# A change to a kernel

A Trainium2 kernel in Tile. Each change is traced through the code before it is run; then its result is given, and at the end why.

## The inputs

From the reference program:

~~~python
D_MODEL = 1024
BATCH = 1
SEQ = 512
DEPTH = 1
HEAD_DIM = 64
SSD_HEADS = 16
SSD_GROUPS = 2
SSD_STATE = 128
SSD_CONV = 4
SSD_CHUNK = 128
SSD_WIDTH = SSD_HEADS * HEAD_DIM
SSD_BC_WIDTH = SSD_GROUPS * SSD_STATE
SSD_XBC_WIDTH = SSD_WIDTH + 2 * SSD_BC_WIDTH
FOX_HEADS = 16
FOX_WIDTH = FOX_HEADS * HEAD_DIM
Q_BLOCK = 128
MIX_WIDTH = SSD_WIDTH + FOX_WIDTH
D_FF = 2816
FFN_CONV = 3
NORM_EPS = 1e-6
Z_END = SSD_WIDTH
XBC_END = Z_END + SSD_XBC_WIDTH
DT_END = XBC_END + SSD_HEADS
Q_END = DT_END + FOX_WIDTH
K_END = Q_END + FOX_WIDTH
V_END = K_END + FOX_WIDTH
IN_COLS = V_END + FOX_HEADS
kernel_name = 'hybrid_ssd_fox_convffn_layer'
_drawn_inputs = setup_inputs
def setup_inputs(seed: int = 0) -> dict:
    key = jax.random.key(seed)
    ks = jax.random.split(key, 20)
    L = DEPTH
    def nrm(k, shape, scale):
        return jax.random.normal(k, shape, jnp.float32) * scale
    def gain(k, n):
        return 1.0 + 0.02 * jax.random.normal(k, (L, n), jnp.float32)
    dt = jnp.exp(jax.random.uniform(ks[5], (L, SSD_HEADS), jnp.float32, math.log(1e-3), math.log(1e-1)))
    dt_bias = dt + jnp.log(-jnp.expm1(-dt))
    return {
        'x': nrm(ks[0], (BATCH, SEQ, D_MODEL), 1.0),
        'norm_mix_w': gain(ks[1], D_MODEL),
        'w_in': nrm(ks[2], (L, D_MODEL, IN_COLS), D_MODEL ** -0.5),
        'ssd_conv_w': nrm(ks[3], (L, SSD_CONV, SSD_XBC_WIDTH), SSD_CONV ** -0.5),
        'ssd_conv_b': nrm(ks[4], (L, SSD_XBC_WIDTH), 0.02),
        'ssd_dt_bias': dt_bias,
        'ssd_a_log': jnp.log(jax.random.uniform(ks[6], (L, SSD_HEADS), jnp.float32, 1.0, 16.0)),
        'ssd_d': 1.0 + 0.1 * jax.random.normal(ks[7], (L, SSD_HEADS), jnp.float32),
        'ssd_norm_w': gain(ks[8], SSD_WIDTH),
        'fox_f_bias': jax.random.uniform(ks[9], (L, FOX_HEADS), jnp.float32, 2.0, 5.0),
        'fox_q_norm_w': gain(ks[10], HEAD_DIM),
        'fox_k_norm_w': gain(ks[11], HEAD_DIM),
        'w_out': nrm(ks[12], (L, MIX_WIDTH, D_MODEL), MIX_WIDTH ** -0.5),
        'norm_ffn_w': gain(ks[13], D_MODEL),
        'w_up': nrm(ks[14], (L, D_MODEL, 2 * D_FF), D_MODEL ** -0.5),
        'ffn_conv_w': nrm(ks[15], (L, FFN_CONV, 2 * D_FF), FFN_CONV ** -0.5),
        'ffn_conv_b': nrm(ks[16], (L, 2 * D_FF), 0.02),
        'w_down': nrm(ks[17], (L, D_FF, D_MODEL), D_FF ** -0.5),
    }
def setup_inputs(seed=0):
    import zlib
    import numpy as np
    out = dict(_drawn_inputs(seed))
    spreads = {}
    factors = {'norm_mix_w': 2.676,
     'ssd_conv_b': 3.407,
     'ssd_norm_w': 4.867,
     'fox_q_norm_w': 8.0,
     'fox_k_norm_w': 8.0,
     'norm_ffn_w': 4.27,
     'ffn_conv_b': 4.466,
     'ssd_d': 22.612}
    for name, (base, spread) in spreads.items():
        noise = np.random.default_rng([zlib.crc32(name.encode()), seed]).standard_normal(out[name].shape)
        drawn = base * np.exp(spread * noise) if base else spread * noise
        out[name] = jnp.asarray(drawn.astype(out[name].dtype))
    for name, factor in factors.items():
        out[name] = (out[name] * factor).astype(out[name].dtype)
    return out
~~~

## The kernel

This version passes the check below.

~~~python
from contextlib import ExitStack
import concourse.bass as bass
import concourse.tile as tile
from concourse import mybir
from concourse._compat import with_exitstack
from concourse.masks import make_identity
F32 = mybir.dt.float32
F32R = mybir.dt.float32r
AF = mybir.ActivationFunctionType
ALU = mybir.AluOpType
AX = mybir.AxisListType
PSUM = bass.MemoryType.PSUM
P = 128
SEQ = 512
D = 1024
NK = D // P
NTB = SEQ // P
EPS = 1e-6
NEG = -1e30
SSD_HEADS = 16
GROUPS = 2
HPG = SSD_HEADS // GROUPS
FOX_GROUPS = 4
FOX_HPG = 4
HD = 64
D_FF = 2816
NFF = D_FF // P
AHEAD = 2000
WARM = 8
ACT_SQ = (1, 3, 5, 7)
LOW_PART = {
    "feat": "pddddddddp",
    "o0": "dp",
    "o2": "dp",
    "o4": "pd",
    "o5": "pd",
    "o7": "pd",
    "qk1": "dppd",
    "qk2": "pppd",
    "qk3": "dddd",
    "v0": "dd",
    "v1": "pd",
    "v2": "pd",
    "v3": "dd",
    "z1": "pdpd",
}
C_MIX, C_SCW, C_SCB, C_FCW, C_FCB, C_QW, C_KW, C_END = 0, 8, 56, 68, 200, 244, 245, 246
@with_exitstack
def tile_hybrid_layer(
    ctx: ExitStack,
    tc: tile.TileContext,
    x: bass.AP,
    xT: bass.AP,
    wdtf: bass.AP,
    wz: bass.AP,
    wxbc: bass.AP,
    wqkv: bass.AP,
    wout: bass.AP,
    wup: bass.AP,
    wdown: bass.AP,
    pcol: bass.AP,
    norm_ffn_w: bass.AP,
    pdtf: bass.AP,
    ftri: bass.AP,
    ssd_norm_w: bass.AP,
    ssd_d: bass.AP,
    out: bass.AP,
):
    nc = tc.nc
    act, dve, pool, pe = nc.scalar, nc.vector, nc.gpsimd, nc.tensor
    cp = ctx.enter_context(tc.tile_pool(name="cp", bufs=1))
    wp = ctx.enter_context(tc.tile_pool(name="wp", bufs=2))
    pg = ctx.enter_context(tc.tile_pool(name="pg", bufs=3, space=PSUM))
    pm = ctx.enter_context(tc.tile_pool(name="pm", bufs=4, space=PSUM))
    po = ctx.enter_context(tc.tile_pool(name="po", bufs=1, space=PSUM))
    dp = ctx.enter_context(tc.tile_pool(name="dp", bufs=1, space=bass.MemoryType.DRAM))
    cs_d = dp.tile([P, P], F32, tag="cs_d", name="cs_d")
    cf_d = dp.tile([16, NTB, P], F32, tag="cf_d", name="cf_d")
    def raw(ap):
        return ap.bitcast(F32)
    taken = {}
    def low_part(key):
        order = LOW_PART.get(key, "p")
        n = taken.get(key, 0)
        taken[key] = n + 1
        return dve if order[n % len(order)] == "d" else pool
    def load_split(src, sub=None):
        r = wp.tile([P, 1024], F32, tag="wraw", name="wraw", bufs=5)
        nc.sync.dma_start(r, src)
        h = wp.tile([P, 1024], F32R, tag="wh", name="wh")
        l = wp.tile([P, 1024], F32R, tag="wl", name="wl")
        act.copy(h, r)
        (sub or dve).tensor_tensor(out=l, in0=r, in1=raw(h), op=ALU.subtract)
        return h, l
    def mm3(o, ah, al, bh, bl, start, stop, grouped=True):
        kw = {} if grouped else {"skip_group_check": True}
        pe.matmul(o, ah, bh, start=start, stop=False, **kw)
        pe.matmul(o, ah, bl, start=False, stop=False, **kw)
        pe.matmul(o, al, bh, start=False, stop=stop, **kw)
    def bank(name="g"):
        return pg.tile([P, 512], F32, tag="g", name=name)
    def mbank(name="m"):
        return pm.tile([P, 512], F32, tag="m", name=name)
    def rsqrt(dst, src, scale, shape):
        dve.tensor_scalar(out=dst, in0=src, scalar1=scale, scalar2=EPS, op0=ALU.mult, op1=ALU.add)
        pool.tensor_tensor(out=dst, in0=dst, in1=mhalf[:, 0 : shape], op=ALU.pow)
    pc = cp.tile([P, C_END], F32, tag="pc", name="pc")
    ident = cp.tile([P, P], F32, tag="ident", name="ident")
    make_identity(nc, ident)
    ones = cp.tile([P, P], F32, tag="ones", name="ones")
    dve.memset(ones, 1.0)
    mhalf = cp.tile([P, 16], F32, tag="mhalf", name="mhalf")
    dve.memset(mhalf, -0.5)
    warm = cp.tile([P, 16], F32, tag="warm", name="warm")
    act.copy(warm, mhalf)
    x2 = cp.tile([P, NTB, D], F32, tag="x2", name="x2")
    def token_scale(rr, bc, ss, diag_pool):
        rsqrt(rr, ss, 1.0 / D, NTB)
        dg = diag_pool.tile([P, NTB, P], F32, tag="diag", name="diag", bufs=1)
        dve.tensor_mul(
            dg, ident[:, None, :].broadcast_to([P, NTB, P]), rr[:, :, None].broadcast_to([P, NTB, P])
        )
        ps = mbank("rbc")
        pe.matmul(ps, ones, dg.rearrange("p a b -> p (a b)"), start=True, stop=True)
        act.copy(bc, ps)
    pxt = ctx.enter_context(tc.tile_pool(name="pxt", bufs=1))
    actx = ExitStack()
    pa = actx.enter_context(tc.tile_pool(name="pa", bufs=1))
    xh = pxt.tile([P, NK, SEQ], F32R, tag="xh", name="xh")
    xl = pxt.tile([P, NK, SEQ], F32R, tag="xl", name="xl")
    R = pa.tile([P, SEQ], F32, tag="R", name="R")
    r = cp.tile([P, NTB], F32, tag="r", name="r")
    rhalf = cp.tile([P, NTB], F32, tag="rhalf", name="rhalf")
    dsk = pa.tile([P, SSD_HEADS], F32, tag="dsk", name="dsk")
    tokS = pa.tile([P, 2, NTB, 32], F32, tag="tokS", name="tokS")
    nacs = pa.tile([P, NTB, SSD_HEADS], F32, tag="nacs", name="nacs")
    eacs = pa.tile([P, NTB, SSD_HEADS], F32, tag="eacs", name="eacs")
    px_ctx = ExitStack()
    px = px_ctx.enter_context(tc.tile_pool(name="px", bufs=1))
    first = [wp.tile([P, 1024], F32R, tag=t, name=t) for t in ("wh", "wl")]
    wdt = px.tile([P, NK, 64], F32R, tag="wdt", name="wdt")
    def load_x(k):
        xr = px.tile([P, SEQ], F32, tag="xr", name="xr", bufs=NK)
        nc.sync.dma_start(xr, xT[k])
        return xr
    def load_first(half):
        c = slice(half * 512, (half + 1) * 512)
        w = px.tile([P, 512], F32, tag="wr", name="wr", bufs=2)
        nc.sync.dma_start(w, wxbc[8][:, c])
        return c, w
    def split_first(c, w):
        act.copy(first[0][:, c], w)
        dve.tensor_tensor(out=first[1][:, c], in0=w, in1=raw(first[0][:, c]), op=ALU.subtract)
    def split_x(k, xr):
        w = pc[:, C_MIX + k : C_MIX + k + 1]
        act.activation(xh[:, k, :], xr, AF.Copy, scale=w)
        dve.scalar_tensor_tensor(
            out=xl[:, k, :], in0=xr, scalar=w, in1=raw(xh[:, k, :]), op0=ALU.mult, op1=ALU.subtract
        )
    def load_dt():
        w = px.tile([P, NK, 32], F32, tag="wdr", name="wdr")
        nc.sync.dma_start(w.rearrange("p k m -> p (k m)"), wdtf)
        act.copy(wdt[:, :, 0:32], w)
        pool.tensor_tensor(out=wdt[:, :, 32:64], in0=w, in1=raw(wdt[:, :, 0:32]), op=ALU.subtract)
    pdt, b0, spin = bank(), bank(), bank()
    for _ in range(WARM):
        pe.matmul(spin[:, :P], ones, ones, start=True, stop=True)
    load_dt()
    sqs = []
    for k in range(NK):
        xr = load_x(k)
        if k == 0:
            nc.sync.dma_start(pc[:, 0:NK], pcol[:, 0:NK])
        split_x(k, xr)
        sq = px.tile([P, SEQ], F32, tag="sq", name="sq", bufs=NK)
        if k in ACT_SQ:
            act.activation(sq, xr, AF.Square)
        else:
            pool.tensor_tensor(out=sq, in0=xr, in1=xr, op=ALU.mult)
        sqs.append(sq)
        if k in (1, 3):
            split_first(*load_first(k // 2))
    for k in range(NK):
        pe.matmul(pdt[:64, :], wdt[:, k, :], xh[:, k, :], start=k == 0, stop=False, skip_group_check=True)
        pe.matmul(pdt[:32, :], wdt[:, k, 0:32], xl[:, k, :], start=False, stop=k == NK - 1, skip_group_check=True)
        c = slice(k * P, (k + 1) * P)
        mm3(b0, first[0][:, c], first[1][:, c], xh[:, k, :], xl[:, k, :], k == 0, k == NK - 1)
    nc.sync.dma_start(pc[:, NK:], pcol[:, NK:])
    qw8 = cp.tile([P, 1], F32, tag="qw8", name="qw8")
    dve.tensor_scalar(out=qw8, in0=pc[:, C_QW : C_QW + 1], scalar1=HD**-0.5, scalar2=None, op0=ALU.mult)
    kw = pc[:, C_KW : C_KW + 1]
    half_w = cp.tile([P, C_FCW], F32, tag="half_w", name="half_w")
    dve.tensor_scalar(out=half_w, in0=pc[:, 0:C_FCW], scalar1=0.5, scalar2=None, op0=ALU.mult)
    def feature_tile(src, o=None):
        h, l = src if isinstance(src, tuple) else load_split(src, sub=low_part("feat"))
        o = bank() if o is None else o
        for k in range(NK):
            mm3(
                o, h[:, k * P : (k + 1) * P], l[:, k * P : (k + 1) * P], xh[:, k, :], xl[:, k, :],
                k == 0, k == NK - 1,
            )
        return o
    second = load_split(wxbc[10], sub=low_part("second"))
    for k in range(1, NK):
        dve.tensor_add(sqs[0], sqs[0], sqs[k])
    with tc.high_priority(AHEAD):
        for tb in range(NTB):
            pe.matmul(spin[:, tb : tb + 1], sqs[0][:, tb * P : (tb + 1) * P], ones[:, 0:1], start=True, stop=True)
        token_scale(r, R, spin[:, 0:NTB], px)
    dve.tensor_scalar(out=rhalf, in0=r, scalar1=0.5, scalar2=None, op0=ALU.mult)
    px_ctx.close()
    def out_proj(pairs, m, halves=(0, 1)):
        for half in halves:
            ws = [load_split(wout[pair, half], sub=low_part("o%d" % pairs[0])) for pair in pairs]
            for tb in range(NTB):
                s = slice(tb * P, (tb + 1) * P)
                o = bank("po")
                for n, (h, l) in enumerate(ws):
                    for j in range(2):
                        k = 2 * n + j
                        c = slice(j * 512, (j + 1) * 512)
                        mm3(o, m[k][0][:, s], m[k][1][:, s], h[:, c], l[:, c], k == 0, k == 2 * len(pairs) - 1)
                dst = x2[:, tb, half * 512 : (half + 1) * 512]
                dve.tensor_add(dst, o, dst)
    pss_ctx = ExitStack()
    pss = pss_ctx.enter_context(tc.tile_pool(name="pss", bufs=1, reuse_waits="tile"))
    def tmp(tag, name):
        return pss.tile([P, 512], F32, tag=tag, name=name, bufs=4 if tag == "t" else 2)
    def dt_f():
        v = cp.tile([P, 3], F32, tag="v", name="v")
        nc.sync.dma_start(v, pdtf)
        carry = pss.tile([P, P], F32, tag="yt", name="carry", bufs=2)
        nc.sync.dma_start(carry, ftri)
        sgn = v[:, 0:1]
        sb = cp.tile([P, 1], F32, tag="sb", name="sb")
        dve.tensor_mul(sb, sgn, v[:, 1:2])
        mv = cp.tile([P, 1], F32, tag="mv", name="mv")
        act.activation(mv, v[:, 2:3], AF.Exp)
        dve.tensor_scalar(out=mv, in0=mv, scalar1=-1.0, scalar2=None, op0=ALU.mult)
        def pdtile(name):
            tags = {"u": "y", "e": "y", "den": "state", "q": "yt", "ser": "xdt", "ad": "state", "cs": "xdt"}
            return tmp(tags[name], name)[:, :P]
        u = pdtile("u")
        e = pdtile("e")
        for c in range(NTB):
            s, rows = slice(c * P, (c + 1) * P), slice(c * 32, (c + 1) * 32)
            act.copy(u[rows], pdt[32:64, s])
            dve.tensor_add(u[rows], pdt[0:32, s], u[rows])
            dve.tensor_mul(u[rows], u[rows], R[rows, s])
        dve.tensor_scalar(out=u, in0=u, scalar1=sgn, scalar2=sb, op0=ALU.mult, op1=ALU.add)
        dve.scalar_tensor_tensor(out=e, in0=u, scalar=-1.0, in1=u, op0=ALU.mult, op1=ALU.min)
        act.activation(e, e, AF.Exp)
        den = pdtile("den")
        dve.tensor_scalar(out=den, in0=e, scalar1=2.0, scalar2=None, op0=ALU.add)
        dve.reciprocal(den, den)
        dve.tensor_mul(e, e, den)
        q = pdtile("q")
        dve.tensor_mul(q, e, e)
        ser = pdtile("ser")
        dve.tensor_scalar(out=ser, in0=q, scalar1=1.0 / 17, scalar2=None, op0=ALU.mult)
        for n in (15, 13, 11, 9, 7, 5, 3):
            dve.scalar_tensor_tensor(out=ser, in0=ser, scalar=1.0 / n, in1=q, op0=ALU.add, op1=ALU.mult)
        dve.scalar_tensor_tensor(out=ser, in0=ser, scalar=1.0, in1=e, op0=ALU.add, op1=ALU.mult)
        dve.tensor_scalar(out=u, in0=u, scalar1=0.0, scalar2=None, op0=ALU.max)
        dve.scalar_tensor_tensor(out=ser, in0=ser, scalar=2.0, in1=u, op0=ALU.mult, op1=ALU.add)
        ad = pdtile("ad")
        dve.tensor_scalar(out=ad, in0=ser, scalar1=mv, scalar2=None, op0=ALU.mult)
        cs = pdtile("cs")
        dve.tensor_tensor_scan(out=cs, data0=ones, data1=ad, initial=0.0, op0=ALU.mult, op1=ALU.add)
        pt = mbank("pt")
        pe.matmul(pt[:, 256:257], carry, cs[:, P - 1 : P], start=True, stop=True)
        dve.tensor_scalar(out=cs, in0=cs, scalar1=pt[:, 256:257], scalar2=None, op0=ALU.add)
        nc.sync.dma_start(cs_d, cs)
        for c in range(NTB):
            nc.sync.dma_start(cf_d[:, c, :], cs[c * 32 + 16 : (c + 1) * 32, :])
        for j, t in enumerate((ser, cs)):
            pe.transpose(pt[:, j * P : (j + 1) * P], t, ident)
        dve.tensor_copy(tokS.rearrange("p a b c -> p (a b c)"), pt[:, 0:256])
        dve.tensor_scalar(out=nacs, in0=tokS[:, 1, :, 0:16], scalar1=-1.0, scalar2=None, op0=ALU.mult)
        act.activation(eacs, tokS[:, 1, :, 0:16], AF.Exp)
        nc.sync.dma_start(dsk, ssd_d[0:1, :].to_broadcast([P, SSD_HEADS]))
    def token_block(src, key="tb"):
        tiles = [bank("pq") for _ in range(2)]
        for kh in range(2):
            h, l = load_split(src[kh], sub=low_part(key))
            for b in range(2):
                for j in range(4):
                    k = 4 * kh + j
                    for c in range(2):
                        tb = 2 * b + c
                        s = slice(tb * P, (tb + 1) * P)
                        mm3(
                            tiles[b][:, c * 256 : (c + 1) * 256], xh[:, k, s], xl[:, k, s],
                            h[:, j * 256 : (j + 1) * 256], l[:, j * 256 : (j + 1) * 256],
                            k == 0 and c == 0, k == NK - 1, grouped=False,
                        )
        return tiles
    def ssd_proj(g):
        x_tok = [pss.tile([P, 512], F32, tag="x_tok", name="x_tok", bufs=7) for _ in range(NTB)]
        bT = pss.tile([P, SEQ], F32, tag="bT", name="bT", bufs=2)
        cT = pss.tile([P, SEQ], F32, tag="cT", name="cT", bufs=2)
        b_tok = pss.tile([P, NTB, P], F32, tag="b_tok", name="b_tok", bufs=2)
        gz = [pss.tile([P, 512], F32, tag="gz", name="gz", bufs=6) for _ in range(NTB)]
        for j in [8 + g, 10 + g] + list(range(4 * g, 4 * g + 4)):
            o = early.pop(j, None) or feature_tile(wxbc[j])
            xp = tmp("t", "xp")
            dve.tensor_mul(xp, o, R)
            dst = bT if j in (8, 9) else cT if j > 9 else tmp("t", "xs")
            cw = C_SCW + 4 * j
            act.activation(
                dst, xp, AF.Identity, scale=half_w[:, cw + 3 : cw + 4], bias=half_w[:, C_SCB + j : C_SCB + j + 1]
            )
            for s in range(1, 4):
                dve.scalar_tensor_tensor(
                    out=dst[:, s:], in0=xp[:, : SEQ - s], scalar=half_w[:, cw + 3 - s : cw + 4 - s], in1=dst[:, s:],
                    op0=ALU.mult, op1=ALU.add,
                )
            act.activation(xp, dst, AF.Tanh)
            dve.scalar_tensor_tensor(out=dst, in0=xp, scalar=1.0, in1=dst, op0=ALU.add, op1=ALU.mult)
            if j < 10:
                t = po.tile([P, 512], F32, tag="o", name="xT")
                for c in range(NTB):
                    pe.transpose(t[:, c * P : (c + 1) * P], dst[:, c * P : (c + 1) * P], ident)
                tv = t.rearrange("p (c f) -> p c f", c=NTB)
                if j < 8:
                    jj = j - 4 * g
                    for c in range(NTB):
                        act.copy(x_tok[c][:, jj * P : (jj + 1) * P], tv[:, c, :])
                else:
                    act.copy(b_tok, tv)
        for half in range(2):
            tiles = token_block(wz[2 * g + half], "z%d" % g)
            for tb in range(NTB):
                o = tiles[tb // 2][:, (tb % 2) * 256 : (tb % 2 + 1) * 256]
                dst = gz[tb][:, half * 256 : (half + 1) * 256]
                th = pss.tile([P, 256], F32, tag="th", name="th", bufs=2)
                act.activation(dst, o, AF.Copy, scale=rhalf[:, tb : tb + 1])
                act.activation(th, o, AF.Tanh, scale=rhalf[:, tb : tb + 1])
                dve.scalar_tensor_tensor(out=dst, in0=th, scalar=1.0, in1=dst, op0=ALU.add, op1=ALU.mult)
        return x_tok, bT, cT, b_tok, gz
    def heads(ap):
        return ap.rearrange("p (h d) -> p h d", h=HPG)
    def per_head(ap):
        return ap[:, :, None].broadcast_to([P, HPG, HD])
    def ssd_scan(g, x_tok, bT, cT, b_tok, gz):
        mh = pa.tile([P, 4, SEQ], F32R, tag="msh", name="msh")
        ml = pa.tile([P, 4, SEQ], F32R, tag="msl", name="msl")
        hs = slice(g * HPG, (g + 1) * HPG)
        nwb = pss.tile([P, 512], F32, tag="nwb", name="nwb", bufs=1)
        nc.sync.dma_start(nwb, ssd_norm_w[0:1, g * 512 : (g + 1) * 512].to_broadcast([P, 512]))
        state = None
        for c in range(NTB):
            s = slice(c * P, (c + 1) * P)
            sc = pss.tile([P, HPG, P], F32, tag="sc", name="sc", bufs=2)
            nc.sync.dma_start(sc, cs_d[None, c * 32 + g * HPG : c * 32 + (g + 1) * HPG, :].to_broadcast([P, HPG, P]))
            last = sc[:, :, P - 1]
            xdt = pss.tile([P, 512], F32, tag="xdt", name="xdt", bufs=2)
            pool.tensor_tensor(out=heads(xdt), in0=heads(x_tok[c]), in1=per_head(tokS[:, 0, c, hs]), op=ALU.mult)
            if c < NTB - 1:
                dte = pss.tile([P, 2, HPG], F32, tag="dte", name="dte", bufs=2)
                dve.tensor_sub(dte[:, 0, :], last, tokS[:, 1, c, hs])
                dve.tensor_copy(dte[:, 1, :], last)
                act.activation(dte, dte, AF.Exp)
            pool.affine_select(
                out=sc, in_=sc, pattern=[[0, HPG], [1, P]], compare_op=ALU.is_ge, fill=NEG, base=0,
                channel_multiplier=-1,
            )
            for h in range(HPG):
                act.activation(sc[:, h, :], sc[:, h, :], AF.Exp, bias=nacs[:, c, g * HPG + h : g * HPG + h + 1])
            cb = mbank("cb")
            pe.matmul(cb[:, :P], bT[:, s], cT[:, s], start=True, stop=True)
            dve.tensor_mul(sc, sc, cb[:, None, :P].broadcast_to([P, HPG, P]))
            yd = mbank("yd")
            for h in range(HPG):
                pe.matmul(yd[:, h * HD : (h + 1) * HD], sc[:, h, :], xdt[:, h * HD : (h + 1) * HD], start=True, stop=True)
            y = tmp("y", "y")
            pool.tensor_tensor(out=heads(y), in0=heads(x_tok[c]), in1=per_head(dsk[:, hs]), op=ALU.mult)
            dve.tensor_add(y, yd, y)
            if c > 0:
                yo = mbank("yo")
                pe.matmul(yo, cT[:, s], state, start=True, stop=True)
                t = tmp("yt", "yt")
                dve.tensor_mul(heads(t), heads(yo), per_head(eacs[:, c, hs]))
                dve.tensor_add(y, y, t)
            if c < NTB - 1:
                dve.tensor_mul(heads(xdt), heads(xdt), per_head(dte[:, 0, :]))
                st = mbank("st")
                pe.matmul(st, b_tok[:, c, :], xdt, start=True, stop=True)
                new = pss.tile([P, 512], F32, tag="state", name="state", bufs=2)
                if state is None:
                    dve.tensor_copy(new, st)
                else:
                    pool.tensor_tensor(out=heads(new), in0=heads(state), in1=per_head(dte[:, 1, :]), op=ALU.mult)
                    dve.tensor_add(new, st, new)
                state = new
            dve.tensor_mul(y, y, gz[c])
            ss = pss.tile([P, 1], F32, tag="ss", name="ss", bufs=2)
            t = tmp("yt", "yt")
            act.activation(t, y, AF.Square, accum_out=ss)
            rsqrt(ss, ss, 1.0 / 512, 1)
            dve.scalar_tensor_tensor(
                out=y, in0=y, scalar=ss, in1=nwb, op0=ALU.mult, op1=ALU.mult
            )
            tp = mbank("yT")
            for j in range(4):
                pe.transpose(tp[:, j * P : (j + 1) * P], y[:, j * P : (j + 1) * P], ident)
            tv = tp.rearrange("p (j f) -> p j f", j=4)
            act.copy(mh[:, :, s], tv)
            dve.tensor_sub(ml[:, :, s], tv, raw(mh[:, :, s]))
        return [(mh[:, j, :], ml[:, j, :]) for j in range(4)]
    pq_ctx = ExitStack()
    def qk_proj(gi, t):
        tiles = token_block(wqkv[gi, t], "qk%d" % gi)
        tok = pa.tile([P, NTB, 256], F32, tag="tok", name="tok", bufs=4)
        ms = pa.tile([P, 16], F32, tag="ms", name="ms", bufs=2)
        for tb in range(NTB):
            o = tiles[tb // 2][:, (tb % 2) * 256 : (tb % 2 + 1) * 256]
            act.activation(tok[:, tb, :], o, AF.Copy, scale=r[:, tb : tb + 1])
            sq = pa.tile([P, 256], F32, tag="sq", name="sq", bufs=2)
            act.activation(sq, o, AF.Square, scale=r[:, tb : tb + 1])
            dve.tensor_reduce(
                out=ms[:, tb * 4 : tb * 4 + 4], in_=sq.rearrange("p (a b) -> p a b", b=HD), op=ALU.add, axis=AX.X
            )
        rsqrt(ms, ms, 1.0 / HD, 16)
        tv = tok.rearrange("p t (h d) -> p (t h) d", d=HD)
        dve.tensor_mul(tv, tv, ms[:, :, None].broadcast_to([P, 16, HD]))
        return tok
    def v_proj(gi):
        tiles = token_block(wqkv[gi, 2], "v%d" % gi)
        v = [pa.tile([P, NTB, 2, 2 * HD], F32R, tag="v", name="v", bufs=4) for _ in range(2)]
        for pr in range(2):
            for tb in range(NTB):
                c = (tb % 2) * 256 + pr * P
                o = tiles[tb // 2][:, c : c + P].rearrange("p (h d) -> p h d", d=HD)
                act.activation(v[pr][:, tb, :, 0:HD], o, AF.Copy, scale=r[:, tb : tb + 1])
                dve.scalar_tensor_tensor(
                    out=v[pr][:, tb, :, HD:], in0=o, scalar=r[:, tb : tb + 1], in1=raw(v[pr][:, tb, :, 0:HD]),
                    op0=ALU.mult, op1=ALU.subtract,
                )
        return v
    LO, HI = slice(0, HD), slice(HD, P)
    HALVES = ((LO, HI), (HI, LO))
    QOFF = (0, 128, 384, 768)
    def fox_qk(pair, tq, tk):
        qs = [pf.tile([P, SEQ], F32R, tag="qs", name="qs", bufs=4) for _ in range(2)]
        ks = [pf.tile([P, 2, SEQ], F32R, tag="ks", name="ks", bufs=4) for _ in range(2)]
        pr = pair % 2
        for tok, w in ((tk, kw), (tq, qw8)):
            t = mbank("qkT")
            for tb in range(NTB):
                pe.transpose(t[:, tb * P : (tb + 1) * P], tok[:, tb, pr * P : (pr + 1) * P], ident)
            for hd, (own, other) in enumerate(HALVES):
                src, sw = t[own, :], w[own]
                if tok is tq:
                    h, l = qs[hd][own, :], qs[hd][other, :]
                else:
                    h, l = ks[hd][own, 0, :], ks[hd][own, 1, :]
                act.activation(h, src, AF.Copy, scale=sw)
                dve.scalar_tensor_tensor(out=l, in0=src, scalar=sw, in1=raw(h), op0=ALU.mult, op1=ALU.subtract)
                if tok is tk:
                    nc.sync.dma_start(raw(ks[hd][other, :, :]), raw(ks[hd][own, :, :]))
        osum = pf.tile([P, SEQ], F32, tag="osum", name="osum", bufs=2)
        return qs, ks, osum
    def fox_probs(head, qs, ks):
        cum = pf.tile([P, SEQ], F32, tag="cum", name="cum", bufs=2)
        nc.sync.dma_start(
            cum, cf_d.rearrange("h c t -> h (c t)")[head : head + 1, :].to_broadcast([P, SEQ])
        )
        nm = pf.tile([P, NTB], F32, tag="nm", name="nm", bufs=2)
        sm = pf.tile([P, NTB], F32, tag="sm", name="sm", bufs=2)
        bias = pf.tile([P, 1280], F32, tag="bias", name="bias", bufs=2)
        prob = pf.tile([P, 1280], F32, tag="prob", name="prob", bufs=2)
        for qb in range(NTB):
            n = (qb + 1) * P
            b = bias[:, QOFF[qb] : QOFF[qb] + n]
            edge = tokS[:, 1, qb, 16 + head : 17 + head]
            if qb == 0:
                act.activation(b, cum[:, :n], AF.Identity, scale=-1.0, bias=edge)
            else:
                (dve if qb == 2 else pool).tensor_scalar(
                    out=b, in0=cum[:, :n], scalar1=-1.0, scalar2=edge, op0=ALU.mult, op1=ALU.add
                )
            pool.affine_select(
                out=b[:, n - P :], in_=b[:, n - P :], pattern=[[-1, P]], compare_op=ALU.is_ge, fill=NEG, base=0,
                channel_multiplier=1,
            )
        for qb in range(NTB):
            n = (qb + 1) * P
            b = bias[:, QOFF[qb] : QOFF[qb] + n]
            p = prob[:, QOFF[qb] : QOFF[qb] + n]
            sps = mbank("S")
            qst = qs[:, qb * P : (qb + 1) * P]
            pe.matmul(sps[:, :n], qst, ks[:, 0, :n], start=True, stop=False)
            pe.matmul(sps[:, :n], qst, ks[:, 1, :n], start=False, stop=True)
            dve.tensor_tensor_reduce(
                out=p, in0=sps[:, :n], in1=b, scale=-1.0, scalar=-NEG, op0=ALU.add, op1=ALU.min,
                accum_out=nm[:, qb : qb + 1],
            )
            act.activation(p, p, AF.Exp, scale=-1.0, bias=nm[:, qb : qb + 1], accum_out=sm[:, qb : qb + 1])
        dve.reciprocal(sm, sm)
        for qb in range(NTB):
            p = prob[:, QOFF[qb] : QOFF[qb] + (qb + 1) * P]
            dve.tensor_scalar(out=p, in0=p, scalar1=sm[:, qb : qb + 1], scalar2=None, op0=ALU.mult)
        return prob
    def fox_values(head, prob, v, osum):
        lh = head % 2
        own, other = HALVES[head % 2]
        where = {}
        for n, kbs in enumerate(((0,), (1, 3), (2,))):
            w = sum(SEQ - kb * P for kb in kbs)
            t = mbank("pT")
            ph = pf.tile([P, w], F32R, tag="ph%d" % n, name="ph", bufs=2 if n == 0 else 1)
            pl = pf.tile([P, w], F32R, tag="pl%d" % n, name="pl", bufs=2 if n == 0 else 1)
            w = 0
            for kb in kbs:
                where[kb] = (ph, pl, w)
                for qb in range(kb, NTB):
                    o = QOFF[qb] + kb * P
                    pe.transpose(t[:, w : w + P], prob[:, o : o + P], ident)
                    w += P
            act.copy(ph, t[:, :w])
            dve.tensor_sub(pl, t[:, :w], raw(ph))
        o = po.tile([P, 512], F32, tag="o", name="o")
        for kb in range(NTB):
            ph, pl, w = where[kb]
            s = slice(w, w + SEQ - kb * P)
            cols = o[:, kb * P :]
            if kb < NTB - 1:
                passes = ((P, slice(0, P), ph), (HD, slice(0, HD), pl))
            else:
                passes = ((HD, slice(0, HD), ph), (HD, slice(HD, P), ph), (HD, slice(0, HD), pl))
            for n, (m, vc, pt) in enumerate(passes):
                pe.matmul(
                    cols[:m], v[:, kb, lh, vc], pt[:, s], start=kb == 0 and n == 0, stop=kb == NTB - 1,
                    skip_group_check=True,
                )
        act.copy(osum[own, :], o[other, :])
        dve.tensor_add(osum[own, :], o[own, :], osum[own, :])
        if head % 2 == 0:
            return None
        mh = pf.tile([P, SEQ], F32R, tag="mfh", name="mfh", bufs=2)
        ml = pf.tile([P, SEQ], F32R, tag="mfl", name="mfl", bufs=2)
        act.copy(mh, osum)
        dve.tensor_sub(ml, osum, raw(mh))
        return mh, ml
    def urgent():
        return tc.high_priority(AHEAD)
    early = {8: b0, 10: feature_tile(second), 0: feature_tile(wxbc[0], po.tile([P, 512], F32, tag="o", name="j0"))}
    dt_f()
    st0 = ssd_proj(0)
    with urgent():
        m0 = ssd_scan(0, *st0)
    for tb in range(NTB):
        nc.sync.dma_start(x2[:, tb, :], x[tb * P : (tb + 1) * P, :])
    st1 = ssd_proj(1)
    for pair in range(2):
        out_proj((pair,), m0[2 * pair : 2 * pair + 2])
    with urgent():
        m1 = ssd_scan(1, *st1)
    qk, vs = {}, {}
    def project(g):
        qk[g] = [qk_proj(g, 0), qk_proj(g, 1)]
    def project_v(g):
        vs[g] = v_proj(g)
    project(0)
    project_v(0)
    pss_ctx.close()
    pf_ctx = ExitStack()
    pf = pf_ctx.enter_context(tc.tile_pool(name="pf", bufs=1, reuse_waits="tile"))
    pairs, probs, mf = {}, {}, []
    def start_pair(p):
        with urgent():
            pairs[p] = fox_qk(p, *qk[p // 2])
    def start_head(n):
        qs, ks, _ = pairs[n // 2]
        with urgent():
            probs[n] = fox_probs(n, qs[n % 2], ks[n % 2])
    def end_head(n):
        with urgent():
            m = fox_values(n, probs.pop(n), vs[n // 4][n % 4 // 2], pairs[n // 2][2])
        if m is not None:
            mf.append(m)
    fillers = {0: ["q1"], 3: ["v1"], 4: ["q2", "v2"], 5: ["o0"], 8: ["q3"], 9: ["a", "o1"], 10: ["v3"], 12: ["o2"], 15: ["b"]}
    def fill(name):
        if name == "a":
            out_proj((2,), m1[0:2])
        elif name == "b":
            out_proj((3,), m1[2:4])
        elif name[0] == "q":
            project(int(name[1:]))
        elif name[0] == "v":
            project_v(int(name[1:]))
        else:
            g = int(name[1:])
            out_proj((4 + g,), mf[2 * g : 2 * g + 2])
    start_pair(0)
    start_head(0)
    start_head(1)
    for n in range(16):
        for f in fillers.get(n, ()):
            fill(f)
        if n % 2 == 0 and n < 14:
            start_pair(n // 2 + 1)
        end_head(n)
        if n + 2 < 16:
            start_head(n + 2)
    out_proj((7,), mf[6:8])
    hh = pxt.tile([P, NK, SEQ], F32R, tag="xh", name="hh")
    hl = pxt.tile([P, NK, SEQ], F32R, tag="xl", name="hl")
    nw = pa.tile([P, D], F32, tag="tok", name="nw", bufs=4)
    nc.sync.dma_start(nw, norm_ffn_w.to_broadcast([P, D]))
    for half in range(2):
        c = slice(half * 512, (half + 1) * 512)
        ks = slice(half * 4, half * 4 + 4)
        for tb in range(NTB):
            s = slice(tb * P, (tb + 1) * P)
            with urgent():
                xw = pa.tile([P, 512], F32, tag="tok", name="xw", bufs=4)
                (dve if (half, tb) == (1, 3) else pool).tensor_tensor(out=xw, in0=x2[:, tb, c], in1=nw[:, c], op=ALU.mult)
                t = mbank("hT")
                for j in range(4):
                    pe.transpose(t[:, j * P : (j + 1) * P], xw[:, j * P : (j + 1) * P], ident)
                tv = t.rearrange("p (j f) -> p j f", j=4)
                act.copy(hh[:, ks, s], tv)
                dve.tensor_sub(hl[:, ks, s], tv, raw(hh[:, ks, s]))
    pf_ctx.close()
    actx.close()
    pb = ctx.enter_context(tc.tile_pool(name="pb", bufs=1, reuse_waits="tile"))
    NH = NFF // 2
    HT = SEQ // 2
    N1, N2 = slice(0, 512), slice(512, 1024)
    def operand(slot=None):
        if slot is None:
            hl_ = [pb.tile([P, NH, HT], F32R, tag=t, name=t, bufs=2) for t in ("oh", "ol")]
            return hl_[0], hl_[1]
        pair_ = [pxt.tile([P, NK, SEQ], F32R, tag=t, name="o" + t) for t in ("xh", "xl")]
        return tuple(
            t.rearrange("p a b -> p (a b)")[:, 0 : NH * HT].rearrange("p (a b) -> p a b", b=HT) for t in pair_
        )
    a11, a12 = operand(), operand()
    a22 = pb.tile([P, NH, HT], F32, tag="a22", name="a22")
    S1, S2, S3, S4 = [pb.tile([P, NH, HT], F32, tag="S%d" % n, name="sum%d" % n) for n in (1, 2, 3, 4)]
    r2 = pb.tile([P, NTB], F32, tag="r2", name="r2")
    ss = pb.tile([P, NTB], F32, tag="ss", name="ss")
    UNITS = [(k, min(k + 2, NH)) for k in range(0, NH, 2)]
    B11, B12, B21, B22 = 0, 1, 2, 3
    def part(q, u):
        return wdown[q, :, UNITS[u][0] * 512 : UNITS[u][1] * 512]
    def load_unit(q, u):
        rw = wp.tile([P, 1024], F32, tag="wraw", name="wraw", bufs=5)
        nc.sync.dma_start(rw[:, 0 : (UNITS[u][1] - UNITS[u][0]) * 512], part(q, u))
        return rw
    turn = [0]
    def split_unit(u, src):
        n = (UNITS[u][1] - UNITS[u][0]) * 512
        where = pb if turn[0] % 3 == 2 else wp
        turn[0] += 1
        h = where.tile([P, 1024], F32R, tag="wh", name="wh")
        l = where.tile([P, 1024], F32R, tag="wl", name="wl")
        act.copy(h[:, :n], src[:, :n])
        dve.tensor_tensor(out=l[:, :n], in0=src[:, :n], in1=raw(h[:, :n]), op=ALU.subtract)
        return h, l
    pu_ctx = ExitStack()
    pu = pu_ctx.enter_context(tc.tile_pool(name="pu", bufs=1, reuse_waits="tile"))
    R2 = pu.tile([P, SEQ], F32, tag="R2", name="R2")
    def up_proj(fs, cuts):
        ws = [load_split(wup[f]) for f in fs]
        os = [bank("up") for _ in fs]
        w = SEQ // cuts
        for cut in range(cuts):
            s = slice(cut * w, (cut + 1) * w)
            for o, (h, l) in zip(os, ws):
                for k in range(NK):
                    ks = slice(k * P, (k + 1) * P)
                    mm3(
                        o[:, s], h[:, ks], l[:, ks], hh[:, k, s], hl[:, k, s], k == 0 and cut == 0, k == NK - 1,
                        grouped=cuts == 1,
                    )
        return os
    early = up_proj((0, NFF), 2)
    for tb in range(NTB):
        junk = pu.tile([P, D], F32, tag="junk", name="junk", bufs=2)
        act.activation(junk, x2[:, tb, :], AF.Square, accum_out=ss[:, tb : tb + 1])
    token_scale(r2, R2, ss, pu)
    def split_into(o, src, lo, hi):
        act.copy(o[0][:, lo:hi, :], src[:, lo:hi, :])
        dve.tensor_sub(o[1][:, lo:hi, :], src[:, lo:hi, :], raw(o[0][:, lo:hi, :]))
    def gated(j):
        both = []
        for part in range(2):
            f = part * NFF + j
            o = early[part] if j == 0 else up_proj((f,), 1)[0]
            xp = pu.tile([P, SEQ], F32, tag="up", name="up", bufs=3)
            dve.tensor_mul(xp, o, R2)
            a = pu.tile([P, SEQ], F32, tag="ua", name="ua", bufs=5)
            cw = C_FCW + 3 * f
            act.activation(a, xp, AF.Identity, scale=pc[:, cw + 2 : cw + 3], bias=pc[:, C_FCB + f : C_FCB + f + 1])
            for s in range(1, 3):
                dve.scalar_tensor_tensor(
                    out=a[:, s:], in0=xp[:, : SEQ - s], scalar=pc[:, cw + 2 - s : cw + 3 - s], in1=a[:, s:],
                    op0=ALU.mult, op1=ALU.add,
                )
            both.append(a)
        act.activation(both[0], both[0], AF.Silu)
        return both
    def sums(j, g, k, val):
        g1, g2 = g[:, 0:HT], g[:, HT:]
        pool.tensor_tensor(out=k, in0=k, in1=val, op=ALU.mult)
        k1, k2 = k[:, 0:HT], k[:, HT:]
        act.copy(a12[0][:, j, :], k1)
        dve.tensor_sub(a12[1][:, j, :], k1, raw(a12[0][:, j, :]))
        act.copy(a22[:, j, :], k2)
        pool.tensor_tensor(out=S1[:, j, :], in0=g2, in1=k2, op=ALU.subtract)
        pool.tensor_tensor(out=S2[:, j, :], in0=S1[:, j, :], in1=g1, op=ALU.subtract)
        pool.tensor_tensor(out=S4[:, j, :], in0=k1, in1=S2[:, j, :], op=ALU.add)
    for j in range(NH):
        g, val = gated(j)
        pool.tensor_tensor(out=g, in0=g, in1=val, op=ALU.mult)
        act.copy(a11[0][:, j, :], g[:, 0:HT])
        dve.tensor_sub(a11[1][:, j, :], g[:, 0:HT], raw(a11[0][:, j, :]))
        pool.tensor_tensor(out=S3[:, j, :], in0=g[:, 0:HT], in1=g[:, HT:], op=ALU.subtract)
        k, val = gated(j + NH)
        if j < NH - 1:
            sums(j, g, k, val)
    ready = [split_unit(u, load_unit(B11, u)) for u in range(3)]
    sums(NH - 1, g, k, val)
    pu_ctx.close()
    pt_ = ctx.enter_context(tc.tile_pool(name="pt", bufs=1, reuse_waits="tile"))
    T = [pt_.tile([P, 512 * (b - a)], F32, tag="T%d" % a, name="T%d" % a) for a, b in UNITS]
    def fresh(q, u):
        nc.sync.dma_start(T[u], part(q, u))
    def gather(q, u):
        nc.gpsimd.dma_start(T[u], part(q, u), accum_op=ALU.add)
    Y, Z, X1, X2 = (
        [mbank("Y") for _ in range(2)], [mbank("Z") for _ in range(2)], [bank("X") for _ in range(2)], None
    )
    ADD, SUB = ALU.add, ALU.subtract
    PRODUCTS = (
        (B11, None, Y, True, ((0, 0, ADD, False),)),
        (B21, None, X1, True, ((0, 0, ADD, True),)),
        (None, S1, Z, True, ((2, 512, ADD, False),)),
        (None, S2, Y, False, ((0, 512, SUB, False),)),
        (None, a22, X2, True, ((2, 0, ADD, False),)),
        (None, S3, Y, False, ((2, 0, ADD, True), (2, 512, SUB, True))),
        (B22, S4, Z, False, ((0, 512, ADD, True),)),
    )
    def next_sum(n, u):
        if n == 0:
            fresh(B11, u)
            gather(B12, u)
        elif n in (2, 3):
            gather(B22 if n == 2 else B21, u)
        elif n == 4:
            fresh(B22, u)
            gather(B12, u)
    ops = [a11, a12]
    for n, (quarter, _, tiles, start, adds) in enumerate(PRODUCTS):
        nxt = PRODUCTS[n + 1][1] if n + 1 < len(PRODUCTS) else None
        if nxt is not None:
            ops.append(operand(1 if n % 3 == 1 else None))
        tiles = [bank("X") for _ in range(2)] if tiles is None else tiles
        lhs = ops[n]
        final = n == len(PRODUCTS) - 1
        held = []
        for u, (lo, hi) in enumerate(UNITS):
            if n == 0 and u < len(ready):
                h, l = ready[u]
            else:
                h, l = split_unit(u, T[u] if quarter is None else load_unit(quarter, u))
            next_sum(n, u)
            if nxt is not None and u in (1, 2, 3):
                split_into(ops[n + 1], nxt, 4 * (u - 1), min(4 * u, NH))
            held.append((lo, hi, h, l))
            if u == len(UNITS) - 2:
                continue
            todo = [(k, i, b) for b in held for k in range(b[0], b[1]) for i in range(2)]
            held = []
            if u == len(UNITS) - 1:
                todo.sort(key=lambda t: t[1])
            for k, i, (lo_, _, h_, l_) in todo:
                c = slice((k - lo_) * 512, (k - lo_ + 1) * 512)
                s = slice(i * P, (i + 1) * P)
                mm3(
                    tiles[i], lhs[0][:, k, s], lhs[1][:, k, s], h_[:, c], l_[:, c], start and k == 0, k == NH - 1,
                    grouped=False,
                )
                if k == NH - 1:
                    for row, col, op, done in adds:
                        tb = row + i
                        cuts = 2 if final and i == 1 else 1
                        w = 512 // cuts
                        for cut in range(cuts):
                            c = slice(cut * w, (cut + 1) * w)
                            oc = slice(col + cut * w, col + (cut + 1) * w)
                            dve.tensor_tensor(out=x2[:, tb, oc], in0=x2[:, tb, oc], in1=tiles[i][:, c], op=op)
                            if done:
                                nc.sync.dma_start(out[tb * P : (tb + 1) * P, oc], x2[:, tb, oc])
def _feature(w, np):
    k, n = w.shape
    return np.ascontiguousarray(w.reshape(k // 128, 128, n // 128, 128).transpose(2, 1, 0, 3)).reshape(n // 128, 128, k)
def _pairs(w, np):
    k, n = w.shape
    return np.ascontiguousarray(w.reshape(k // 256, 2, 128, n // 512, 512).transpose(0, 3, 2, 1, 4)).reshape(
        k // 256, n // 512, 128, 1024
    )
def _lay_out(i, np):
    w_in = i["w_in"][0]
    x = i["x"][0]
    def cols(v):
        return v.reshape(-1, 128).T
    def taps(v):
        t, n = v.shape
        return v.reshape(t, n // 128, 128).transpose(2, 1, 0).reshape(128, -1)
    dt, f = w_in[:, 2560:2576], w_in[:, 5648:5664]
    dtf = np.concatenate([dt, f], axis=1)
    qw, kw = i["fox_q_norm_w"][0], i["fox_k_norm_w"][0]
    pcol = np.concatenate(
        [
            cols(i["norm_mix_w"][0]), taps(i["ssd_conv_w"][0]), cols(i["ssd_conv_b"][0]),
            taps(i["ffn_conv_w"][0]), cols(i["ffn_conv_b"][0]), np.concatenate([qw, qw])[:, None],
            np.concatenate([kw, kw])[:, None],
        ],
        axis=1,
    )
    db, fb, al = i["ssd_dt_bias"][0], i["fox_f_bias"][0], i["ssd_a_log"][0]
    one = np.ones(16, np.float32)
    rows = [np.concatenate([one, -one]), np.concatenate([db, fb]), np.concatenate([al, np.zeros_like(al)])]
    pdtf = np.tile(np.stack(rows, axis=1), (4, 1))
    ftri = np.kron(np.triu(np.ones((4, 4), np.float32), 1), np.diag(np.repeat(np.float32([0, 1]), 16)))
    return {
        "x": x,
        "xT": x.T.reshape(8, 128, 512),
        "wdtf": dtf.reshape(8, 128, 32).transpose(1, 0, 2).reshape(128, 256),
        "wz": w_in[:, 0:1024].reshape(2, 4, 128, 4, 256).transpose(3, 0, 2, 1, 4).reshape(4, 2, 128, 1024),
        "wxbc": _feature(w_in[:, 1024:2560], np),
        "wqkv": w_in[:, 2576:5648].reshape(2, 4, 128, 3, 4, 256).transpose(4, 3, 0, 2, 1, 5).reshape(4, 3, 2, 128, 1024),
        "wout": _pairs(i["w_out"][0], np),
        "wup": _feature(i["w_up"][0], np),
        "wdown": i["w_down"][0].reshape(2, 11, 128, 2, 512).transpose(0, 3, 2, 1, 4).reshape(4, 128, 5632),
        "pcol": pcol,
        "norm_ffn_w": i["norm_ffn_w"],
        "pdtf": pdtf,
        "ftri": ftri,
        "ssd_norm_w": i["ssd_norm_w"],
        "ssd_d": i["ssd_d"],
    }
def kernel(**inputs):
    import numpy as _np
    import concourse.bacc as _bacc
    from concourse.bass_utils import run_bass_kernel_spmd as _run
    nc = _bacc.Bacc("TRN2", target_bir_lowering=False, num_devices=1, dynamic_dma_scratch_size=1024)
    arrays, args = {}, {}
    laid = _lay_out({k: _np.asarray(v) for k, v in inputs.items()}, _np)
    for name, a in laid.items():
        a = _np.ascontiguousarray(a)
        arrays[f"in_{name}_dram"] = a
        args[name] = nc.dram_tensor(f"in_{name}_dram", a.shape, mybir.dt.from_np(a.dtype), kind="ExternalInput").ap()
    o = nc.dram_tensor("out_0_dram", (SEQ, D), F32, kind="ExternalOutput").ap()
    with tile.TileContext(nc, schedule_with_timeline_sim=True) as tc:
        tile_hybrid_layer(tc, **args, out=o)
    res = _run(nc, [arrays], core_ids=[0])
    return res.results[0]["out_0_dram"].reshape(1, SEQ, D)
~~~

## The check

Each version is built for the chip and then run in the instruction-level simulator with its race detector on. The run must end, and the outputs must be finite and agree with the reference within bounds. A version can fail by a data race, a semaphore race, a deadlock, NaN or inf, wrong values, a read of memory that it has not written, or a refusal by the build. The simulator fills memory that was never written with NaN and refuses most reads of bytes that still belong to an earlier tile. Tile gives a tile its slot at its first write; tiles of one tag take their slots in the order in which the code first writes them, while other ready work may be reordered; a deadlock over slots is found when the kernel is built.

## Change 1, to the kernel above

~~~diff
--- before.py
+++ after.py
@@ -30,11 +30,11 @@
 ACT_SQ = (1, 3, 5, 7)
 LOW_PART = {
     "feat": "pddddddddp",
-    "o0": "dp",
-    "o2": "dp",
-    "o4": "pd",
-    "o5": "pd",
-    "o7": "pd",
+    "o0": "d",
+    "o2": "d",
+    "o4": "d",
+    "o6": "d",
+    "o7": "d",
     "qk1": "dppd",
     "qk2": "pppd",
     "qk3": "dddd",
@@ -87,8 +87,8 @@
     def load_split(src, sub=None):
         r = wp.tile([P, 1024], F32, tag="wraw", name="wraw", bufs=5)
         nc.sync.dma_start(r, src)
-        h = wp.tile([P, 1024], F32R, tag="wh", name="wh")
-        l = wp.tile([P, 1024], F32R, tag="wl", name="wl")
+        h = wp.tile([P, 1024], F32R, tag="wh", name="wh", bufs=3)
+        l = wp.tile([P, 1024], F32R, tag="wl", name="wl", bufs=3)
         act.copy(h, r)
         (sub or dve).tensor_tensor(out=l, in0=r, in1=raw(h), op=ALU.subtract)
         return h, l
@@ -137,7 +137,7 @@
     eacs = pa.tile([P, NTB, SSD_HEADS], F32, tag="eacs", name="eacs")
     px_ctx = ExitStack()
     px = px_ctx.enter_context(tc.tile_pool(name="px", bufs=1))
-    first = [wp.tile([P, 1024], F32R, tag=t, name=t) for t in ("wh", "wl")]
+    first = [wp.tile([P, 1024], F32R, tag=t, name=t, bufs=3) for t in ("wh", "wl")]
     wdt = px.tile([P, NK, 64], F32R, tag="wdt", name="wdt")
     def load_x(k):
         xr = px.tile([P, SEQ], F32, tag="xr", name="xr", bufs=NK)
@@ -212,16 +212,23 @@
     def out_proj(pairs, m, halves=(0, 1)):
         for half in halves:
             ws = [load_split(wout[pair, half], sub=low_part("o%d" % pairs[0])) for pair in pairs]
-            for tb in range(NTB):
-                s = slice(tb * P, (tb + 1) * P)
-                o = bank("po")
+            banks = {}
+            for t0 in (0, 2):
                 for n, (h, l) in enumerate(ws):
-                    for j in range(2):
-                        k = 2 * n + j
-                        c = slice(j * 512, (j + 1) * 512)
-                        mm3(o, m[k][0][:, s], m[k][1][:, s], h[:, c], l[:, c], k == 0, k == 2 * len(pairs) - 1)
-                dst = x2[:, tb, half * 512 : (half + 1) * 512]
-                dve.tensor_add(dst, o, dst)
+                    for tb in (t0, t0 + 1):
+                        s = slice(tb * P, (tb + 1) * P)
+                        if n == 0:
+                            banks[tb] = bank("po")
+                        for j in range(2):
+                            k = 2 * n + j
+                            c = slice(j * 512, (j + 1) * 512)
+                            mm3(
+                                banks[tb], m[k][0][:, s], m[k][1][:, s], h[:, c], l[:, c],
+                                k == 0, k == 2 * len(pairs) - 1,
+                            )
+                        if n == len(ws) - 1:
+                            dst = x2[:, tb, half * 512 : (half + 1) * 512]
+                            dve.tensor_add(dst, banks[tb], dst)
     pss_ctx = ExitStack()
     pss = pss_ctx.enter_context(tc.tile_pool(name="pss", bufs=1, reuse_waits="tile"))
     def tmp(tag, name):
@@ -427,16 +434,15 @@
         return tok
     def v_proj(gi):
         tiles = token_block(wqkv[gi, 2], "v%d" % gi)
-        v = [pa.tile([P, NTB, 2, 2 * HD], F32R, tag="v", name="v", bufs=4) for _ in range(2)]
-        for pr in range(2):
-            for tb in range(NTB):
-                c = (tb % 2) * 256 + pr * P
-                o = tiles[tb // 2][:, c : c + P].rearrange("p (h d) -> p h d", d=HD)
-                act.activation(v[pr][:, tb, :, 0:HD], o, AF.Copy, scale=r[:, tb : tb + 1])
-                dve.scalar_tensor_tensor(
-                    out=v[pr][:, tb, :, HD:], in0=o, scalar=r[:, tb : tb + 1], in1=raw(v[pr][:, tb, :, 0:HD]),
-                    op0=ALU.mult, op1=ALU.subtract,
-                )
+        v = pa.tile([P, NTB, 4, 2 * HD], F32R, tag="v", name="v", bufs=2)
+        for tb in range(NTB):
+            c = (tb % 2) * 256
+            o = tiles[tb // 2][:, c : c + 256].rearrange("p (h d) -> p h d", d=HD)
+            act.activation(v[:, tb, :, 0:HD], o, AF.Copy, scale=r[:, tb : tb + 1])
+            dve.scalar_tensor_tensor(
+                out=v[:, tb, :, HD:], in0=o, scalar=r[:, tb : tb + 1], in1=raw(v[:, tb, :, 0:HD]),
+                op0=ALU.mult, op1=ALU.subtract,
+            )
         return v
     LO, HI = slice(0, HD), slice(HD, P)
     HALVES = ((LO, HI), (HI, LO))
@@ -503,7 +509,7 @@
             dve.tensor_scalar(out=p, in0=p, scalar1=sm[:, qb : qb + 1], scalar2=None, op0=ALU.mult)
         return prob
     def fox_values(head, prob, v, osum):
-        lh = head % 2
+        lh = head % 4
         own, other = HALVES[head % 2]
         where = {}
         for n, kbs in enumerate(((0,), (1, 3), (2,))):
@@ -553,8 +559,7 @@
     for tb in range(NTB):
         nc.sync.dma_start(x2[:, tb, :], x[tb * P : (tb + 1) * P, :])
     st1 = ssd_proj(1)
-    for pair in range(2):
-        out_proj((pair,), m0[2 * pair : 2 * pair + 2])
+    out_proj((0, 1), m0)
     with urgent():
         m1 = ssd_scan(1, *st1)
     qk, vs = {}, {}
@@ -577,22 +582,24 @@
             probs[n] = fox_probs(n, qs[n % 2], ks[n % 2])
     def end_head(n):
         with urgent():
-            m = fox_values(n, probs.pop(n), vs[n // 4][n % 4 // 2], pairs[n // 2][2])
+            m = fox_values(n, probs.pop(n), vs[n // 4], pairs[n // 2][2])
         if m is not None:
             mf.append(m)
-    fillers = {0: ["q1"], 3: ["v1"], 4: ["q2", "v2"], 5: ["o0"], 8: ["q3"], 9: ["a", "o1"], 10: ["v3"], 12: ["o2"], 15: ["b"]}
+    fillers = {
+        0: ["q1"], 3: ["v1"], 4: ["q2", "v2"], 5: ["a0"], 8: ["q3"], 9: ["a1"], 10: ["v3"], 11: ["o0"], 13: ["o1"],
+        15: ["b"],
+    }
     def fill(name):
-        if name == "a":
-            out_proj((2,), m1[0:2])
+        if name[0] == "a":
+            out_proj((2, 3), m1, halves=(int(name[1:]),))
         elif name == "b":
-            out_proj((3,), m1[2:4])
+            out_proj((6,), mf[4:6])
         elif name[0] == "q":
             project(int(name[1:]))
         elif name[0] == "v":
             project_v(int(name[1:]))
         else:
-            g = int(name[1:])
-            out_proj((4 + g,), mf[2 * g : 2 * g + 2])
+            out_proj((4, 5), mf[0:4], halves=(int(name[1:]),))
     start_pair(0)
     start_head(0)
     start_head(1)
@@ -650,13 +657,10 @@
         rw = wp.tile([P, 1024], F32, tag="wraw", name="wraw", bufs=5)
         nc.sync.dma_start(rw[:, 0 : (UNITS[u][1] - UNITS[u][0]) * 512], part(q, u))
         return rw
-    turn = [0]
     def split_unit(u, src):
         n = (UNITS[u][1] - UNITS[u][0]) * 512
-        where = pb if turn[0] % 3 == 2 else wp
-        turn[0] += 1
-        h = where.tile([P, 1024], F32R, tag="wh", name="wh")
-        l = where.tile([P, 1024], F32R, tag="wl", name="wl")
+        h = wp.tile([P, 1024], F32R, tag="wh", name="wh", bufs=3)
+        l = wp.tile([P, 1024], F32R, tag="wl", name="wl", bufs=3)
         act.copy(h[:, :n], src[:, :n])
         dve.tensor_tensor(out=l[:, :n], in0=src[:, :n], in1=raw(h[:, :n]), op=ALU.subtract)
         return h, l
~~~

### Trace

1. The diff in order:
- `LOW_PART`: keys "o0", "o2", "o4", "o7" become "d", "o5" goes, "o6" is added. This only chooses VectorE or GpSimd for a subtraction.
- `load_split`, `first`: tags `wh` and `wl` of pool `wp` go from 2 slots to 3.
- `out_proj`: weights stay live over all pairs, two `pg` banks are open per `t0`, and k runs over up to 4 `m` entries.
- `v_proj`: one tile `[P, NTB, 4, 2 * HD]`, 2 slots, replaces four half-size slots. `fox_values` takes `lh = head % 4`, `end_head` takes `vs[n // 4]`.
- Calls: `out_proj((0, 1), m0)`; fillers a0 at 5, a1 at 9, o0 at 11, o1 at 13, b at 15. These use `m1`, `mf[0:4]`, `mf[4:6]`.
- `split_unit`: always `wp`, 3 slots; `wh`/`wl` leave `pb`.

2. Engine choice. `out_proj` forms "o%d" from `pairs[0]`: 0, 2, 4, 6, 7. All have keys, and the default is "p" anyway. VectorE subtracts SBUF from SBUF into SBUF, both inputs starting at partition 0. Closed.

3. Space, bytes per partition, rounded to 32.
- cp: 992 + 512 + 512 + 64 + 64 + 16384 + 32 + 32 + 32 + 288 + 96 = 19008.
- wp: 5·4096 + 3·4096 + 3·4096 = 45056.
- pxt: 32768.
- pa: R 2048, dsk 64, tokS 1024, nacs and eacs 512, msh and msl 16384, tok 16384, ms 128, sq 2048, v 2·8192 = 16384; together 54976.
- Common base: 151808.

4. The pools opened above that base.
- px: 16384 + 4096 + 2048 + 1024 + 16384 + 2048 = 41984, total 193792.
- pss: t 8192, y, yt, state and xdt 16384, x_tok 14336, bT, cT and b_tok 12288, gz 12288, th 2048, nwb 2048, sc 8192, dte 128, ss 64; together 75968, total 227776.
- pf: qs 8192, ks 16384, osum 4096, cum 4096, nm and sm 128, bias and prob 20480, ph0 and pl0 8192, ph1 and pl1 4096, ph2 and pl2 2048, mfh and mfl 8192; together 75904, total 227712.
- The Trainium skill's SBUF page gives 224 KiB active, 229376. The kernel sets `dynamic_dma_scratch_size=1024`. If that is the only reserve, 228352 remain and pss fits with 576 to spare. That is tight; small builder constants are not printed.

5. FFN space. 19008 + 45056 + 32768 = 96832. pb: oh and ol 45056, a22 11264, S1 to S4 45056, r2 and ss 64, so 101440. pu: R2 2048, junk 8192, diag 2048, up 6144, ua 10240, so 28672. Total 226944. The T tiles, 22528, are smaller than pu. This fits too.

6. `out_proj` with two pairs. Does the weight ring suffice? `ws` holds 2 of 3 slots for `wh` and `wl`; the next half takes the third, then waits for matmuls of the earlier half, which need nothing later. PSUM: t0 = 0 takes banks for tb 0 and 1, each added into x2 at n = 1; t0 = 2 takes two more out of a ring of 3. Each bank's group is k = 0 start to k = 3 stop, alone in its bank. With one pair, n = 0 is also the last and k stops at 1. Correct values, no slot cycle.

7. Weight pairing. `wout[0]` goes with m[0], m[1] and `wout[1]` with m[2], m[3]; `m0` has four entries. `(2, 3)` with `m1` matches, and `(4, 5)` with `mf[0:4]` matches in index, as does `(6,)` with `mf[4:6]`. `(7,)` keeps `mf[6:8]`. Every half is done once.

8. V tile. `o` is 256 columns viewed as [P, 4, 64], and `v[:, tb, :, 0:HD]` is [P, 4, 64]. The old half `pr` with local head h was column `pr * P + h * 64`, so the new index is 2·pr + h = head % 4. Slots: vs[0] and vs[1] fill both; v2 is projected at n = 4, after vs[0]'s last reader `end_head(3)`; v3 at n = 10 follows vs[1]'s last reader `end_head(7)`. Closed by that order.

9. `msh`/`msl` have one slot each. m0's last readers are in `out_proj((0, 1), m0)`, traced before `ssd_scan(1)`. m1 is read at n = 5 and 9 and nothing rewrites the tag. Closed.

10. `mf` entries. Each comes from `mh = pf.tile([P, SEQ], F32R, tag="mfh", name="mfh", bufs=2)` and the `mfl` line with `bufs=2`. No hunk touches those lines. How many are live now? An entry is appended at odd heads:
- end_head(1): mf[0], slot 0.
- end_head(3): mf[1], slot 1.
- end_head(5): mf[2], the third first write of `mfh`, by `act.copy(mh, osum)`.
Before the change, "o0" at n = 5 was filled ahead of end_head(5) and was the last reader of mf[0:2], so both slots came free. Now n = 5 fills "a0", which reads `m1` only. The readers of mf[0] are the `mm3` calls of `out_proj((4, 5), mf[0:4], ...)` at n = 11 and again at n = 13.

11. Can reordering rescue this? mf[2]'s first write needs mf[0] or mf[1] released. A release depends on all accessors, including the matmuls of fillers o0 and o1 with n = 0 on m[0] and m[1]. Could those run first? In each `t0` pass, the bank's pair-0 matmuls come before pair 1. The matmuls of pair 1 read `mf[2]` and `mf[3]`, which are not written. At t0 = 0 the banks of tb 0 and 1 stay open until those matmuls finish. At t0 = 2, tb = 2 may take the third `pg` bank, but tb = 3 needs a bank whose release waits on `dve.tensor_add(dst, banks[tb], dst)`, and that waits on mf[2] and mf[3]. So mf[0]'s readers at tb = 3 wait for mf[2], and mf[2]'s slot waits for those readers. The cycle closes whatever the priorities. Even without the bank ring, filler o1 at n = 13 would add a second half of readers. The cycle is certain.

12. `split_unit` ring. `ready` holds three pairs in three slots. At n = 0, u = 3 needs ready[0]'s slot, whose matmuls were emitted at u = 0. At u = 4 a unit is held, u = 5 makes two live, and three slots suffice. The next product's u = 0 waits only for earlier matmuls. Closed.

13. Ranking. The certain fault is the `mfh`/`mfl` rings: two slots against four live entries read together at n = 11 and 13, a slot cycle found while the kernel is built. The possible one is space, 576 bytes under the assumed limit, which would show as a refusal instead. Values and indices are otherwise consistent. The forecast is a deadlock over slots at build time.

Verdict before the run: it deadlocks (chance of passing: 3 in 100).

### Result

The version deadlocked.

~~~text
DeadlockException: Deadlock detected!
Tile mfh_3827 (needed by I-3829, InstTensorCopy from kernel.py::549) is waiting for a slot of tag 'mfh' (without tag= or offset=, a tile's tag is its name) of pool 'pf' (bufs=2); all of that tag's slots are held by mfh_2865, mfh_3181.
Tile osum_3902 (needed by I-4397, InstTensorCopy from kernel.py::543) is waiting for a slot of tag 'osum' (without tag= or offset=, a tile's tag is its name) of pool 'pf' (bufs=2); all of that tag's slots are held by osum_2940, osum_3637.
Tile o_4539 (needed by I-4540, InstMatmult from kernel.py::539) is waiting for a slot of tag 'o' (without tag= or offset=, a tile's tag is its name) of pool 'po' (bufs=1); all of that tag's slots are held by o_4387.
Tile ph_4756 (needed by I-4762, InstTensorCopy from kernel.py::527) is waiting for a slot of tag 'ph1' of pool 'pf' (bufs=1); all of that tag's slots are held by ph_4524.
Tile ph_4765 (needed by I-4769, InstTensorCopy from kernel.py::527) is waiting for a slot of tag 'ph2' of pool 'pf' (bufs=1); all of that tag's slots are held by ph_4533.
Tile pT_4916 (needed by I-4919, InstMatmult from kernel.py::525) is waiting for a slot of tag 'm' of pool 'pm' (bufs=4); all of that tag's slots are held by pT_4755, pT_4764, pT_4898, pT_4907.
Tile ph_4899 (needed by I-4905, InstTensorCopy from kernel.py::527) is waiting for a slot of tag 'ph0' of pool 'pf' (bufs=2); all of that tag's slots are held by ph_4515, ph_4747.
Tile bias_5208 (needed by I-5210, InstActivation from kernel.py::484) is waiting for a slot of tag 'bias' (without tag= or offset=, a tile's tag is its name) of pool 'pf' (bufs=2); all of that tag's slots are held by bias_4943, bias_5052.
Tile wh_5103 (needed by I-5105, InstTensorCopy from kernel.py::92) is waiting for a slot of tag 'wh' (without tag= or offset=, a tile's tag is its name) of pool 'wp' (bufs=3); all of that tag's slots are held by wh_4832, wh_4838, wh_5097.
[cut]
~~~

## Trying a fix

Steps 10 and 11 found this fault. `mfh_3827`, wanted by I-3829 at line 549, is the third `mh`, mf[2]; `mfh_2865` and `mfh_3181` are mf[0] and mf[1], filling `bufs=2` until `out_proj((4, 5), mf[0:4], ...)`. The other printed waits likely queue behind it.

~~~diff
--- before.py
+++ after.py
@@ -545,6 +545,8 @@
         if head % 2 == 0:
             return None
-        mh = pf.tile([P, SEQ], F32R, tag="mfh", name="mfh", bufs=2)
-        ml = pf.tile([P, SEQ], F32R, tag="mfl", name="mfl", bufs=2)
+        j = head % 8 // 2
+        if j == 0:
+            mixed[:] = [pa.tile([P, 4, SEQ], F32R, tag=t, name=t) for t in ("msh", "msl")]
+        mh, ml = mixed[0][:, j, :], mixed[1][:, j, :]
         act.copy(mh, osum)
         dve.tensor_sub(ml, osum, raw(mh))
@@ -573,5 +575,5 @@
     pf_ctx = ExitStack()
     pf = pf_ctx.enter_context(tc.tile_pool(name="pf", bufs=1, reuse_waits="tile"))
-    pairs, probs, mf = {}, {}, []
+    pairs, probs, mf, mixed = {}, {}, [], []
     def start_pair(p):
         with urgent():
@@ -587,5 +589,5 @@
             mf.append(m)
     fillers = {
-        0: ["q1"], 3: ["v1"], 4: ["q2", "v2"], 5: ["a0"], 8: ["q3"], 9: ["a1"], 10: ["v3"], 11: ["o0"], 13: ["o1"],
+        0: ["q1", "a0"], 1: ["a1"], 3: ["v1"], 4: ["q2", "v2"], 8: ["q3", "o0"], 9: ["o1"], 10: ["v3"],
         15: ["b"],
     }
~~~

Four entries now share one `msh`/`msl` pair. Fillers a0 and a1 finish with `m1` before end_head(1) writes mf[0]; o0 and o1 finish with mf[0:4] before end_head(9) writes mf[4]. Every `msh`/`msl` slot therefore waits only for earlier code. `pf` shrinks by 8192 bytes, to a total of 219520. The remaining risk is the unchanged `pss` total, 227776, with 576 bytes to spare, or a fault that the deadlock hid. Chance of passing: 85 in 100.

The patched version passed the check.

The run confirms that the patched version builds, ends and agrees with the reference; it was not run on a chip. The patch cures the fault and keeps the two-pair `out_proj` calls. It gives up the later places of a0, a1, o0 and o1, and makes the first `mf` write wait for the readers of `m1`. Another place is the fillers: single-pair calls at 5, 9 and 12, as before the change.

## Why change 1 failed

The deciding rule comes from the section on the check: a tile gets its slot at its first write, and tiles of one tag are first written in code order. A full tag therefore makes the next first write wait for readers of an earlier tile. Before the change, `5: ["o0"]` read `mf[0:2]` ahead of `end_head(5)`, and the fillers at 9 and 12 kept at most two entries live.

On a chip. The build stops while the instructions are being ordered, so no program exists and nothing reaches a chip.

The trace in hindsight. The forecast was right. Step 10 decided it by counting live `mf` entries against `bufs=2`, and step 11 closed the cycle through the 3 `pg` banks. The sentence there that begins "Even without the bank ring" shows no cycle of its own: given enough banks, the added readers of `mf[0]` and `mf[1]` in o1 would need only the third `wh`/`wl` slot, and neither `mf[2]` nor `mf[3]`. Step 4 rested on a guess about the reserve ("If that is the only reserve"). The patched version leaves the `pss` tiles and the pools beneath them at the same sizes, so the doubt over 576 bytes is settled: it fits. It also keeps the merged V tile, the paired `out_proj((0, 1), m0)` and the three-slot `wh`/`wl` rings, so steps 6, 8 and 12 stand.

To carry over. When a change moves a consumer later or makes it take more entries of a list at once, count how many tiles of the producer's tag are live before its next first write, against a `bufs` in lines the diff leaves alone, and check whether the early readers can finish without the later tiles.
